# A change to a kernel

A Trainium2 kernel in Tile. Each change is traced through the code before it is run; then its result is given, and at the end why.

## The inputs

From the reference program:

~~~python
D_MODEL = 2048
BATCH = 1
SEQ = 256
DEPTH = 2
HEAD_DIM = 128
ROPE_THETA = 10000.0
Q_BLK = 128
NSA_HEADS = 8
NSA_KV_HEADS = 2
NSA_GROUP = NSA_HEADS // NSA_KV_HEADS
CMP_LEN = 32
CMP_STRIDE = 16
SEL_LEN = 64
SEL_TOPK = 16
WIN = 512
SEL_FORCE = 1.0e4
SB_HEADS = 8
DIFF_HEADS = 8
LAMBDA_STD = 0.1
N_EVEN = (DEPTH + 1) // 2
N_ODD = DEPTH // 2
DEEPNORM_ALPHA = (2.0 * DEPTH) ** 0.25
DEEPNORM_BETA = (8.0 * DEPTH) ** -0.25
LN_EPS = 1e-5
RMS_EPS = 1e-5
A_Q = NSA_HEADS * HEAD_DIM
A_KV = NSA_KV_HEADS * HEAD_DIM
A_GATES = 3 * NSA_HEADS
B_W = SB_HEADS * HEAD_DIM
EVEN_SIZES = (A_Q, A_KV, A_KV, A_KV, A_KV, A_KV, A_KV, A_GATES, A_Q, B_W, B_W, B_W, B_W)
EVEN_IN = A_Q + 6 * A_KV + A_GATES + A_Q + 4 * B_W
EVEN_OUT = A_Q + B_W
C_W = DIFF_HEADS * 2 * HEAD_DIM
ODD_SIZES = (C_W, C_W, C_W, C_W)
ODD_IN = 4 * C_W
ODD_OUT = C_W
kernel_name = 'hybrid_nsa_stickbreak_diffattn_deepnorm'
_drawn_inputs = setup_inputs
def setup_inputs(seed: int = 0) -> dict:
    key = jax.random.key(seed)
    k = jax.random.split(key, 24)
    nrm = lambda kk, shape, sc: jax.random.normal(kk, shape, jnp.float32) * sc
    d = HEAD_DIM
    return {
        'x': nrm(k[0], (BATCH, SEQ, D_MODEL), 1.0),
        'ev_w_in': nrm(k[1], (N_EVEN, D_MODEL, EVEN_IN), D_MODEL ** -0.5),
        'ev_pe_k': nrm(k[2], (N_EVEN, CMP_LEN, d), 0.1),
        'ev_pe_v': nrm(k[3], (N_EVEN, CMP_LEN, d), 0.1),
        'ev_w1_k': nrm(k[4], (N_EVEN, CMP_LEN * d, d), (CMP_LEN * d) ** -0.5),
        'ev_w2_k': nrm(k[5], (N_EVEN, d, d), d ** -0.5),
        'ev_w1_v': nrm(k[6], (N_EVEN, CMP_LEN * d, d), (CMP_LEN * d) ** -0.5),
        'ev_w2_v': nrm(k[7], (N_EVEN, d, d), d ** -0.5),
        'ev_w_out': nrm(k[8], (N_EVEN, EVEN_OUT, D_MODEL), EVEN_OUT ** -0.5 * DEEPNORM_BETA),
        'ev_ln_g': 1.0 + nrm(k[9], (N_EVEN, D_MODEL), 0.02),
        'ev_ln_b': nrm(k[10], (N_EVEN, D_MODEL), 0.02),
        'od_w_in': nrm(k[11], (N_ODD, D_MODEL, ODD_IN), D_MODEL ** -0.5),
        'od_lq1': nrm(k[12], (N_ODD, d), LAMBDA_STD),
        'od_lk1': nrm(k[13], (N_ODD, d), LAMBDA_STD),
        'od_lq2': nrm(k[14], (N_ODD, d), LAMBDA_STD),
        'od_lk2': nrm(k[15], (N_ODD, d), LAMBDA_STD),
        'od_gn_g': 1.0 + nrm(k[16], (N_ODD, DIFF_HEADS * 2 * d), 0.02),
        'od_w_out': nrm(k[17], (N_ODD, ODD_OUT, D_MODEL), ODD_OUT ** -0.5 * DEEPNORM_BETA),
        'od_ln_g': 1.0 + nrm(k[18], (N_ODD, D_MODEL), 0.02),
        'od_ln_b': nrm(k[19], (N_ODD, D_MODEL), 0.02),
    }
def setup_inputs(seed=0):
    import zlib
    import numpy as np
    out = dict(_drawn_inputs(seed))
    spreads = {}
    factors = {'ev_pe_k': 8.0,
     'ev_pe_v': 8.0,
     'ev_w1_k': 7.295,
     'ev_w2_k': 7.713,
     'ev_ln_g': 2.714,
     'od_lq1': 3.571,
     'od_lk1': 3.935,
     'od_lq2': 5.347,
     'od_lk2': 5.36,
     'od_gn_g': 8.0,
     'od_ln_g': 2.843,
     'od_ln_b': 2.913}
    for name, (base, spread) in spreads.items():
        noise = np.random.default_rng([zlib.crc32(name.encode()), seed]).standard_normal(out[name].shape)
        drawn = base * np.exp(spread * noise) if base else spread * noise
        out[name] = __import__('jax').numpy.asarray(drawn.astype(out[name].dtype))
    for name, factor in factors.items():
        out[name] = (out[name] * factor).astype(out[name].dtype)
    return out
~~~

## The kernel

This version passes the check below.

~~~python
import math
from contextlib import ExitStack
import numpy as np
import concourse.bass as bass
import concourse.tile as tile
from concourse import mybir
from concourse._compat import with_exitstack
F32 = mybir.dt.float32
F32R = mybir.dt.float32r
AF = mybir.ActivationFunctionType
ALU = mybir.AluOpType
P = 128
SEQ = 256
DM = 2048
NK = DM // P
HD = 128
NT = SEQ // P
SCALE = HD ** -0.5
BIG = 1.0e30
ALPHA = 4.0 ** 0.25
LN_EPS = 1e-5
RMS_EPS = 1e-5
LAMBDA_INIT = 0.8 - 0.6 * math.exp(-0.3)
NCMP = 15
STACK = 64 + NCMP
N_WARM = 9
LIMIT = 2
_SIZES = (1024, 256, 256, 256, 256, 256, 256, 24, 1024, 1024, 1024, 1024, 1024)
_NAMES = ("qa", "kc", "vc", "ks", "vs", "kw", "vw", "ga", "gate_a", "qb", "kb", "vb", "gate_b")
_OFF = dict(zip(_NAMES, np.cumsum((0,) + _SIZES[:-1]).tolist()))
EV_WS = (["kc", "vc", "ks", "kw"], "qa", "qb", "kb", "gate_a", "gate_b")
EV_XS_W = 390
_CW = (("cosq", 256), ("sinq", 256), ("cosk", 256), ("sink", 256), ("mpos", 256), ("mneg", 256),
       ("mcmp", 30), ("rowv", 2), ("ident", 128))
_CO = {}
_o = 0
for _n, _w in _CW:
    _CO[_n] = (_o, _w)
    _o += _w
NCST = _o
def _constants():
    pos = np.arange(SEQ, dtype=np.float32)
    inv = np.float32(10000.0) ** (-np.arange(0, HD, 2, dtype=np.float32) / np.float32(HD))
    ang = (pos[:, None] * inv[None, :]).astype(np.float32)
    cos = np.cos(ang).T.astype(np.float32)
    sin = np.sin(ang).T.astype(np.float32)
    c = np.zeros((P, NCST), np.float32)
    def put(name, a):
        o, w = _CO[name]
        c[:, o:o + w] = a
    cc = np.concatenate([cos, cos], 0)
    ss = np.concatenate([sin, -sin], 0)
    put("cosq", cc * np.float32(-SCALE))
    put("sinq", ss * np.float32(-SCALE))
    put("cosk", cc)
    put("sink", ss)
    q = np.arange(P)[:, None]
    k = np.arange(P)[None, :]
    z = np.zeros((P, P), np.float32)
    put("mpos", np.concatenate([z, np.where(k > q, BIG, 0.0)], 1))
    put("mneg", np.concatenate([z, np.where(k >= q, -BIG, 0.0)], 1))
    t = np.arange(SEQ).reshape(NT, P).T[:, :, None]
    n = np.arange(NCMP)[None, None, :]
    put("mcmp", np.where(16 * n + 31 > t, BIG, 0.0).reshape(P, 30))
    put("rowv", np.where(t[:, :, 0] >= 31, 1.0, 0.0))
    put("ident", np.eye(P))
    return c
@with_exitstack
def hybrid_trunk(ctx: ExitStack, tc: tile.TileContext, a):
    nc = tc.nc
    PS = bass.MemoryType.PSUM
    cpool = ctx.enter_context(tc.tile_pool(name="cpool", bufs=1))
    wpool = ctx.enter_context(tc.tile_pool(name="wpool", bufs=1))
    upool = ctx.enter_context(tc.tile_pool(name="upool", bufs=1))
    work = ctx.enter_context(tc.tile_pool(name="work", bufs=1))
    small = ctx.enter_context(tc.tile_pool(name="small", bufs=4))
    pp = ctx.enter_context(tc.tile_pool(name="pp", bufs=1, space=PS))
    NU = 28
    NW = 12
    def unit(name, shape, dt=F32):
        return upool.tile([P] + list(shape), dt, tag="unit", bufs=NU, name=name)
    def wk(name, shape, parts=P, dt=F32):
        return work.tile([parts] + list(shape), dt, tag="w", bufs=NW, name=name)
    def acc(name):
        return pp.tile([P, 512], F32, tag="acc", bufs=4, name=name)
    def ps_s(name):
        return pp.tile([P, 512], F32, tag="m", bufs=4, name=name)
    def ps_t(name):
        return pp.tile([P, 512], F32, tag="m", bufs=4, name=name)
    def ps_o(name):
        return pp.tile([P, 512], F32, tag="m", bufs=4, name=name)
    zero = cpool.tile([P, 512], mybir.dt.bfloat16, name="zero")
    nc.vector.memset(zero, 0.0)
    idle = ps_o("idle")
    for _ in range(N_WARM):
        nc.tensor.matmul(idle, zero[:, :P], zero, start=True, stop=True)
    def split(h, l, src):
        nc.scalar.copy(h, src)
        nc.vector.tensor_sub(l, src, h.bitcast(F32))
    def mm3(o, lhs, rhs, start, stop):
        (ah, al), (bh, bl) = lhs, rhs
        nc.tensor.matmul(o, ah, bh, start=start, stop=False, skip_group_check=True)
        nc.tensor.matmul(o, ah, bl, start=False, stop=False, skip_group_check=True)
        nc.tensor.matmul(o, al, bh, start=False, stop=stop, skip_group_check=True)
    def raw_tile(n):
        return wpool.tile([P, 2048], F32, tag="wr", bufs=3, name="wr")[:, :n]
    def part(name, n):
        return wpool.tile([P, 1024], F32R, tag=name, bufs=4, name=name)[:, :n]
    def unit_part(name, n):
        return unit(name, [1024], F32R)[:, :n]
    def load_split(src, n, alloc=part, pieces=None, m=1):
        raw = raw_tile(n)
        if not pieces:
            nc.sync.dma_start(raw, src)
        out = []
        for s in range(2):
            h, l = alloc("wh", n // 2), alloc("wl", n // 2)
            w = n // 2 // m
            for j in range(m):
                d = slice((m * s + j) * w, (m * s + j + 1) * w)
                if pieces:
                    pieces(m * s + j)
                    nc.sync.dma_start(raw[:, d], src[:, d])
                split(h[:, j * w:(j + 1) * w], l[:, j * w:(j + 1) * w], raw[:, d])
            out.append((h, l))
        return out
    staged = []
    def tick():
        for g in staged[:LIMIT]:
            if next(g, g) is g:
                staged.remove(g)
    def drain():
        while staged:
            tick()
    def ws_block(src, ps, xx, low_first):
        parts = load_split(src.rearrange("p k c -> p (k c)"), 2048)
        h, l = ([z.rearrange("p (k c) -> p k c", c=P) for z in zs] for zs in zip(*parts))
        runs = [(h, ps, slice(0, 2 * SEQ)), (l, ps[:, :SEQ], slice(0, SEQ))]
        if low_first:
            runs.reverse()
        for r, (w, o, cs) in enumerate(runs):
            for k in range(NK):
                nc.tensor.matmul(o, w[k // 8][:, k % 8], xx(k)[:, cs], start=(r + k == 0), stop=(r == 1 and k == NK - 1),
                                 skip_group_check=True)
    def ws_pair(src, i, name, xx):
        out = wk("wsum", [2, SEQ])
        for c in range(2):
            ps = acc(f"{name}{c}")
            ws_block(src[i + c], ps, xx, c == 1)
            nc.scalar.copy(out[:, c], ps[:, SEQ:])
            nc.vector.tensor_add(out[:, c], out[:, c], ps[:, :SEQ])
            tick()
        return out
    def xs_parts(src, w, kc, alloc=part, pieces=None, m=1):
        return load_split(src[:, 4 * kc:4 * kc + 4, :].rearrange("p k c -> p (k c)"), 4 * w, alloc, pieces, m)
    def xs_mm(o, t, parts, half, k0, w, xh, xl, start, stop, c0=0):
        h, l = (p.rearrange("p (k c) -> p k c", c=w) for p in parts[half])
        s = slice(t * P, (t + 1) * P)
        cs = slice(c0, c0 + o.shape[1])
        for j in range(2):
            k = k0 + 2 * half + j
            nc.tensor.matmul(o, xh(k)[:, s], h[:, j, cs], start=(start and j == 0), stop=False)
            nc.tensor.matmul(o, xh(k)[:, s], l[:, j, cs], start=False, stop=False)
            nc.tensor.matmul(o, xl(k)[:, s], h[:, j, cs], start=False, stop=(stop and j == 1))
    def xs_group(src, w, name, xh, xl):
        ps = [acc(f"{name}{t}") for t in range(NT)]
        for kc in range(4):
            parts = xs_parts(src, w, kc)
            for t, half in [(t, half) for t in range(NT) for half in range(2)]:
                xs_mm(ps[t][:, :w], t, parts, half, 4 * kc, w, xh, xl, kc + half == 0, kc + half == 4)
            tick()
        return ps
    def xs_apart(src, name, xh, xl, in_units, orders, ready, n_last=1, m=1):
        parts = [None] * 4
        for t in range(NT):
            n = n_last if t == NT - 1 else 1
            for c in range(n):
                w = 512 // n
                ps = acc(f"{name}{t}{c}")
                for i, kc in enumerate(orders[t]):
                    if parts[kc] is None:
                        parts[kc] = xs_parts(src, 512, kc, unit_part if kc in in_units else part, m=m)
                    for half in range(2):
                        xs_mm(ps[:, :w], t, parts[kc], half, 4 * kc, 512, xh, xl, i + half == 0, i + half == 4, c * w)
                    tick()
                ready(t, c * w, ps[:, :w])
    cst = cpool.tile([P, NCST], F32, name="cst")
    sml = cpool.tile([P, 112], F32, name="sml")
    def C(name):
        o, w = _CO[name]
        return cst[:, o:o + w]
    def new_lhs(name):
        return [unit(f"{name}{i}", [2, 2, SEQ], F32R) for i in range(8)]
    def lhs_of(parts):
        return [lambda k, j=j: parts[k // 2][:, k % 2, j, :] for j in range(2)]
    def both_of(parts):
        return lambda k: parts[k // 2][:, k % 2].rearrange("p j t -> p (j t)")
    def two(parts, j, i):
        return parts[i][:, :, j, :]
    xT = new_lhs("xT")
    xh, xl = lhs_of(xT)
    xx = both_of(xT)
    xraw = [unit("xraw", [4, SEQ]) for _ in range(4)]
    def load_x(i, k, n):
        nc.sync.dma_start(xraw[i][:, k:k + n], a["xT"][:, 4 * i + k:4 * i + k + n, :])
    def split_x(i, k, n):
        xr = xraw[i][:, k:k + n]
        m = min(n, 2)
        for j in range(0, n, m):
            u, b = divmod(4 * i + k + j, 2)
            split(two(xT, 0, u)[:, b:b + m], two(xT, 1, u)[:, b:b + m], xr[:, j:j + m])
    def first_groups(srcs, w):
        ps = [[acc(f"ev0_{t}") for t in range(NT)], [ps_o(f"ev1_{t}") for t in range(NT)]]
        for kc in range(4):
            n = 1 if kc == 0 else 2
            raws = [raw_tile(4 * w) for _ in srcs]
            for k0 in range(0, 4, n):
                load_x(kc, k0, n)
                if k0 % 2 == 0:
                    hl = [(part("wh", 2 * w), part("wl", 2 * w)) for _ in srcs]
                for g, src in enumerate(srcs):
                    begin = kc + k0 + g == 0
                    (nc.scalar if begin else nc.sync).dma_start(
                        raws[g][:, k0 * w:(k0 + n) * w],
                        src[:, 4 * kc + k0:4 * kc + k0 + n, :].rearrange("p k c -> p (k c)"))
                    if begin:
                        nc.scalar.preload_act_table_set("natural_log_exp_and_others")
                split_x(kc, k0, n)
                for g in range(len(srcs)):
                    h, l = (z[:, (k0 % 2) * w:(k0 % 2 + n) * w] for z in hl[g])
                    split(h, l, raws[g][:, k0 * w:(k0 + n) * w])
                    for t in range(NT):
                        s = slice(t * P, (t + 1) * P)
                        for j in range(n):
                            k = 4 * kc + k0 + j
                            o, cs = ps[g][t][:, :w], slice(j * w, (j + 1) * w)
                            nc.tensor.matmul(o, xh(k)[:, s], h[:, cs], start=(k == 0), stop=False)
                            nc.tensor.matmul(o, xh(k)[:, s], l[:, cs], start=False, stop=False)
                            nc.tensor.matmul(o, xl(k)[:, s], h[:, cs], start=False, stop=(k == NK - 1))
        return ps
    first = first_groups([a["ev_xs"][0], a["ev_xs"][1]], EV_XS_W)
    ident = C("ident")
    rst1 = cpool.tile([P, 2, 256], F32, name="rst1")
    rst0 = cpool.tile([P, 2, 128], F32, name="rst0")
    for r in (rst1, rst0):
        nc.gpsimd.memset(r, 1.0)
        nc.gpsimd.memset(r[:, :, r.shape[2] - 1:], 0.0)
    rst = (rst0, rst1)
    nlam = cpool.tile([P, 1], F32, name="nlam")
    gn1 = cpool.tile([P, NK], F32, name="gn1")
    def load_constants():
        nc.sync.dma_start(cst, a["cst"])
        nc.sync.dma_start(sml, a["sml"])
        lqk = wk("lqk", [4, HD])
        nc.sync.dma_start(lqk, bass.AP(tensor=a["lqk"].tensor, offset=a["lqk"].offset, ap=[[0, P], [HD, 4], [1, HD]]))
        lsum = cpool.tile([P, 4], F32, name="lsum")
        ljunk = wk("ljunk", [HD])
        for i in range(2):
            nc.vector.scalar_tensor_tensor(ljunk, lqk[:, 2 * i], 1.0, lqk[:, 2 * i + 1], op0=ALU.mult, op1=ALU.mult,
                                           accum_out=lsum[:, i:i + 1])
        nc.scalar.activation(lsum[:, 2:4], lsum[:, 0:2], AF.Exp)
        nc.vector.scalar_tensor_tensor(nlam, lsum[:, 3:4], LAMBDA_INIT, lsum[:, 2:3], op0=ALU.subtract, op1=ALU.subtract)
        nc.vector.tensor_scalar(gn1, sml[:, 64:80], 1.0 - LAMBDA_INIT, None, op0=ALU.mult)
    def rope(ps, cos, sin, out):
        t1 = wk("rope1", [2, SEQ])
        t2 = wk("rope2", [2, SEQ])
        bc = lambda x: x[:, None, :].to_broadcast([x.shape[0], 2, SEQ])
        nc.vector.tensor_mul(t1, ps, bc(cos))
        nc.vector.tensor_mul(t2[0:64], ps[64:128], bc(sin[64:128]))
        nc.vector.tensor_mul(t2[64:128], ps[0:64], bc(sin[0:64]))
        nc.vector.tensor_add(out, t1, t2)
    def log_sigmoid_parts(g, w, tag):
        e = wk(tag, [512])[:, :w]
        nc.scalar.activation(e, g, AF.Abs)
        nc.scalar.activation(e, e, AF.Exp, scale=-1.0)
        nc.scalar.activation(e, e, AF.Ln, bias=1.0)
        return e
    def sigmoid_from(g, w):
        e = log_sigmoid_parts(g, w, "sg_e")
        nc.vector.scalar_tensor_tensor(e, g, 0.0, e, op0=ALU.min, op1=ALU.subtract)
        nc.scalar.activation(e, e, AF.Exp)
        return e
    def silu(g, w):
        e = sigmoid_from(g, w)
        s = wk("silu", [512])[:, :w]
        nc.vector.tensor_mul(s, e, g)
        return s
    def rsqrt(out, v, n, name):
        y = small.tile([P, n], F32, name=name + "y")
        u = small.tile([P, n], F32, name=name + "u")
        nc.scalar.activation(y, v, AF.Ln)
        nc.scalar.activation(y, y, AF.Exp, scale=-0.5)
        nc.vector.tensor_mul(u, y, y)
        nc.vector.tensor_mul(u, u, v)
        nc.vector.tensor_scalar(u, u, -0.5, 1.5, op0=ALU.mult, op1=ALU.add)
        nc.vector.tensor_mul(out, u, y)
    def softmax_rows(ps, n, mask, name):
        sm = wk(name, [2, 256])
        st = small.tile([P, 6], F32, name=name + "st")
        for c in range(2):
            nc.vector.tensor_tensor_reduce(out=sm[:, c, :n], in0=ps[:, c, :], in1=mask[:, 256 - n:], op0=ALU.add,
                                           op1=ALU.min, scale=1.0, scalar=3.0e38, accum_out=st[:, c:c + 1])
        for c in range(2):
            nc.scalar.activation(sm[:, c, :n], sm[:, c, :n], AF.Exp, scale=-1.0, bias=st[:, c:c + 1],
                                 accum_out=st[:, 2 + c:3 + c])
        nc.vector.reciprocal(st[:, 4:6], st[:, 2:4])
        return sm, st[:, 4:6]
    def transposed(p, t, ps):
        for k in range(t + 1):
            o = (t + k) * P
            nc.tensor.transpose(ps[:, o:o + P], p[:, k * P:(k + 1) * P], ident)
    def add_pv(o, v, pT, start, stop):
        nc.tensor.matmul(o, v(0), pT[:, 0:256], start=start, stop=False, skip_group_check=True)
        nc.tensor.matmul(o[:, P:], v(1), pT[:, 256:384], start=False, stop=stop, skip_group_check=True)
    ws, xs = a["ev_ws"], a["ev_xs"]
    vsw = [unit(f"vsw{i}", [NT, 512], F32R) for i in range(2)]
    vb = [unit(f"vb{i}", [NT, 512]) for i in range(2)]
    gat = cpool.tile([P, NT, 24], F32, name="gat")
    for g in range(4):
        if g == 2:
            load_constants()
        ps = first[g] if g < 2 else xs_group(xs[g], EV_XS_W, f"ev{g}_", xh, xl)
        for t in range(NT):
            if g == 0:
                s = sigmoid_from(ps[t][:, :24], 24)
                nc.vector.tensor_copy(gat[:, t], s)
            c0 = 24 if g == 0 else 0
            while c0 < EV_XS_W:
                d = EV_XS_W * g + c0 - 24
                n = min(EV_XS_W - c0, 512 - d % 512)
                dst = slice(d % 512, d % 512 + n)
                if d < 512:
                    split(vsw[0][:, t, dst], vsw[1][:, t, dst], ps[t][:, c0:c0 + n])
                else:
                    nc.scalar.copy(vb[d // 512 - 1][:, t, dst], ps[t][:, c0:c0 + n])
                c0 += n
    gv = gat.rearrange("p t (h b) -> p t h b", b=3)
    gcmp = cpool.tile([P, NT, 8], F32, name="gcmp")
    nc.vector.tensor_mul(gcmp, gv[:, :, :, 0], C("rowv")[:, :, None].to_broadcast([P, NT, 8]))
    kvT = unit("kvT", [2, 2, SEQ])
    for i in range(2):
        ps = ws_pair(ws, 2 * i, f"kc{i}", xx)
        nc.scalar.copy(kvT[:, i], ps)
    kr = [unit(f"kr{i}", [2, 2, SEQ], F32R) for i in range(2)]
    for i in range(2):
        ps = ws_pair(ws, 4 + 2 * i, f"kr{i}", xx)
        k = wk("kr", [2, SEQ])
        rope(ps, C("cosk"), C("sink"), k)
        split(kr[0][:, :, i, :], kr[1][:, :, i, :], k)
    kcmpT = cpool.tile([P, 2, NCMP], F32, name="kcmpT")
    vcmp = cpool.tile([STACK, 2, HD], F32R, name="vcmp")
    pcTs = unit("pcT", [2, 2 * SEQ], F32R)
    pcT = [pcTs[:STACK, j] for j in range(2)]
    for z in (vcmp.rearrange("p h n -> p (h n)"), *pcT):
        nc.vector.tensor_copy(z, zero[:STACK, :z.shape[1]])
    made = set()
    def compress(i):
        blk = unit("blk", [32, 30])
        base = kvT[:, i, 0, 0:1]
        src = bass.AP(tensor=base.tensor, offset=base.offset,
                      ap=[list(base.ap[0]), [1, 32], [SEQ, 2], [16, NCMP]])
        pe = sml[:, 32 * i:32 * i + 32]
        nc.vector.tensor_add(blk.rearrange("p l (h n) -> p l h n", h=2), src,
                             pe[:, :, None, None].to_broadcast([P, 32, 2, NCMP]))
        w1s = []
        def load_w1(c):
            w1s.append([unit("w1", [8, HD]) for _ in range(2)])
            for j in range(2):
                nc.sync.dma_start(w1s[c][j], a["w1"][i, :, 16 * c + 8 * j:16 * c + 8 * j + 8, :])
        yield
        load_w1(0)
        yield
        load_w1(1)
        ps = ps_s("cmp1")
        for c, w1 in enumerate(w1s):
            for l2 in range(16):
                l = 16 * c + l2
                j = l % 4
                nc.tensor.matmul(ps[32 * j:32 * j + 30, :HD], blk[:, l, :], w1[l2 // 8][:, l2 % 8, :],
                                 start=(l < 4), stop=(l >= 28), skip_group_check=True)
        hs = wk("cmph", [HD])
        h4 = wk("cmph4", [4, HD], 30)
        for j in range(4):
            nc.vector.tensor_copy(h4[:, j], ps[32 * j:32 * j + 30, :HD])
        nc.vector.tensor_add(h4[:, 0:2], h4[:, 0:2], h4[:, 2:4])
        nc.vector.tensor_add(h4[:, 0], h4[:, 0], h4[:, 1])
        e = h4[:, 2]
        nc.scalar.activation(e, h4[:, 0], AF.Abs)
        nc.scalar.activation(e, e, AF.Exp, scale=-1.0)
        nc.scalar.activation(e, e, AF.Ln, bias=1.0)
        nc.vector.scalar_tensor_tensor(e, h4[:, 0], 0.0, e, op0=ALU.min, op1=ALU.subtract)
        nc.scalar.activation(e, e, AF.Exp)
        nc.vector.tensor_mul(hs[:30], h4[:, 0], e)
        for _ in range(2):
            yield
        pt = ps_t("cmpt")
        nc.tensor.transpose(pt[:, :30], hs[:30], ident[:30, :30])
        hT = wk("cmphT", [30])
        nc.vector.tensor_copy(hT, pt[:, :30])
        w2 = wk("w2", [HD])
        nc.sync.dma_start(w2, a["w2"][i])
        yield
        ps2 = ps_s("cmp2")
        if i == 0:
            nc.tensor.matmul(ps2[:, :30], w2, hT, start=True, stop=True)
            nc.vector.tensor_copy(kcmpT.rearrange("p h n -> p (h n)"), ps2[:, :30])
        else:
            for h in range(2):
                nc.tensor.matmul(ps2[:NCMP, h * HD:(h + 1) * HD], hT[:, h * NCMP:(h + 1) * NCMP], w2,
                                 start=True, stop=True)
            v = vcmp.rearrange("p h n -> p (h n)")
            split(v[0:NCMP], v[64:64 + NCMP], ps2[:NCMP, :256])
            nc.scalar.copy(v[32:32 + NCMP], ps2[:NCMP, :256])
        made.add(i)
    oT = new_lhs("oT")
    hold = {}
    def held(i):
        if i // 2 not in hold:
            hold[i // 2] = unit("hold", [4, SEQ])
        return hold[i // 2][:, 2 * (i % 2):2 * (i % 2) + 2]
    def nsa_proj(i):
        ps = ws_pair(ws, 8 + 2 * i, f"qa{i}", xx)
        qc = wk("qc", [2, SEQ])
        nc.scalar.activation(qc, ps, AF.Copy, scale=-SCALE)
        qr = wk("qr", [2, SEQ])
        rope(ps, C("cosq"), C("sinq"), qr)
        qs = unit("qs", [2, 2, SEQ], F32R)
        split(qs[:, 0], qs[:, 1], qr)
        return qc, qs
    def nsa_attn(i, qc, qs):
        while 0 not in made:
            yield
        kv = i // 2
        sc = ps_s("sc")
        scv = sc[:, :60].rearrange("p (h t n) -> p h t n", h=2, t=NT)
        for h in range(2):
            for t in range(NT):
                nc.tensor.matmul(scv[:, h, t, :], qc[:, h, t * P:(t + 1) * P], kcmpT[:, kv, :], start=True, stop=True)
        pc = small.tile([P, 4, NCMP], F32, name="pc", bufs=2)
        stc = small.tile([P, 12], F32, name="stc")
        m2 = C("mcmp")[:, None, :].to_broadcast([P, 2, 30])
        nc.vector.tensor_add(pc.rearrange("p (h t) n -> p h (t n)", h=2), sc[:, :60].rearrange("p (h x) -> p h x", h=2), m2)
        bc4 = lambda x: x[:, :, None].to_broadcast([P, 4, NCMP])
        nc.vector.tensor_reduce(stc[:, 0:4], pc, op=ALU.min, axis=mybir.AxisListType.X)
        nc.vector.tensor_sub(pc, pc, bc4(stc[:, 0:4]))
        nc.scalar.activation(pc, pc, AF.Exp, scale=-1.0)
        nc.vector.tensor_reduce(stc[:, 4:8], pc, op=ALU.add, axis=mybir.AxisListType.X)
        nc.vector.reciprocal(stc[:, 8:12], stc[:, 4:8])
        nc.vector.tensor_mul(stc[:, 8:12].rearrange("p (h t) -> p h t", h=2),
                             stc[:, 8:12].rearrange("p (h t) -> p h t", h=2),
                             gcmp[:, :, 2 * i:2 * i + 2].rearrange("p t h -> p h t"))
        nc.vector.tensor_mul(pc, pc, bc4(stc[:, 8:12]))
        def scores(h):
            hh = 2 * i + h
            out = []
            for t in range(NT):
                n = (t + 1) * P
                s = ps_s("ss")[:, :2 * n].rearrange("p (b n) -> p b n", b=2)
                mm3(s, [qs[:, j, h, t * P:(t + 1) * P] for j in range(2)], [z[:, kv, :, :n] for z in kr], True, True)
                p, r = softmax_rows(s, n, C("mpos"), "sm")
                nc.vector.tensor_mul(r, r, gv[:, t, hh, 1:3])
                for b in range(2):
                    nc.vector.tensor_scalar(p[:, b, :n], p[:, b, :n], r[:, b:b + 1], None, op0=ALU.mult)
                out.append(p)
            return out
        def turned(h, p):
            p0, p1 = ps_t("pT0").rearrange("p (b q) -> p b q", b=2), ps_t("pT1")[:, :256].rearrange("p (b q) -> p b q", b=2)
            for b in range(2):
                nc.tensor.transpose(p0[:, b, :P], p[0][:, b, :P], ident)
                nc.tensor.transpose(p0[:, b, P:], p[1][:, b, :P], ident)
                nc.tensor.transpose(p1[:, b], p[1][:, b, P:], ident)
            split(pk0[0][:, :, h], pk0[1][:, :, h], p0)
            split(pk1[0][:, :, h], pk1[1][:, :, h], p1)
        p0 = scores(0)
        yield
        yield
        tc_ = ps_t("tcmp")
        for x in range(4):
            nc.tensor.transpose(tc_[:NCMP, x * P:(x + 1) * P], pc[:, x, :], ident)
        pT = pcT[i % 2]
        split(pT[0:NCMP], pT[32:32 + NCMP], tc_[:NCMP, :])
        nc.scalar.copy(pT[64:64 + NCMP], tc_[:NCMP, :])
        pk0 = [unit(f"pk0{j}", [2, 2, SEQ], F32R) for j in range(2)]
        pk1 = [wk(f"pk1{j}", [2, 2, P], P, F32R) for j in range(2)]
        turned(0, p0)
        p1 = scores(1)
        yield
        yield
        turned(1, p1)
        yield
        while 1 not in made:
            yield
        po = ps_o("po")
        late = po.rearrange("p (h t) -> p h t", h=2)[:, :, P:]
        v = lambda k, b: [z[:, k, b * 256 + kv * HD:b * 256 + (kv + 1) * HD] for z in vsw]
        for b in range(2):
            mm3(po, v(0, b), [z[:, b].rearrange("p h q -> p (h q)") for z in pk0], b == 0, False)
            mm3(late, v(1, b), [z[:, b] for z in pk1], False, False)
        nc.tensor.matmul(po, vcmp[:, kv], pT, start=False, stop=True, skip_group_check=True)
        po = po.rearrange("p (h t) -> p h t", h=2)
        nc.scalar.copy(held(i), po)
    def sb_proj(i):
        ps = ws_pair(ws, 16 + 2 * i, f"qb{i}", xx)
        qb = wk("qc", [2, SEQ])
        nc.scalar.activation(qb, ps, AF.Copy, scale=SCALE)
        ps = ws_pair(ws, 24 + 2 * i, f"kb{i}", xx)
        kb = wk("qr", [2, SEQ])
        nc.scalar.copy(kb, ps)
        ks = unit("ks", [2, 2, SEQ], F32R)
        split(ks[:, 0], ks[:, 1], kb)
        q1 = wk("q1", [2, 2, P], P, F32R)
        split(q1[:, 0], q1[:, 1], qb[:, :, P:])
        return qb, kb, q1, ks
    def sb_attn(i, qb, kb, q1, ks):
        a = []
        for t in range(NT):
            n = (t + 1) * P
            zp = ps_s("sz")[:, :2 * n]
            for h in range(2):
                o = zp[:, h * n:(h + 1) * n]
                if t == 0:
                    nc.tensor.matmul(o, qb[:, h, :P], kb[:, h, :P], start=True, stop=True)
                else:
                    mm3(o, [q1[:, j, h] for j in range(2)], [ks[:, j, h] for j in range(2)], True, True)
            z = wk("sbz", [512])[:, :2 * n]
            z3 = z.rearrange("p (h n) -> p h n", h=2)
            nc.vector.tensor_add(z3, zp.rearrange("p (h n) -> p h n", h=2),
                                 C("mneg")[:, None, 256 - n:].to_broadcast([P, 2, n]))
            e = log_sigmoid_parts(z, 2 * n, "sbe")
            nc.vector.scalar_tensor_tensor(e, z, 0.0, e, op0=ALU.max, op1=ALU.add)
            cum = wk("sbc", [512])[:, :2 * n]
            nc.vector.tensor_tensor_scan(cum[:, ::-1], rst[t].rearrange("p h n -> p (h n)")[:, ::-1], e[:, ::-1], 0.0,
                                         op0=ALU.mult, op1=ALU.add)
            nc.vector.tensor_sub(z, z, cum)
            nc.scalar.activation(z, z, AF.Exp)
            a.append(z3)
        yield
        yield
        aT = []
        for h in range(2):
            pT = ps_t(f"pTb{h}")
            for t in range(NT):
                transposed(a[t][:, h], t, pT)
            pTs = wk(f"pTs{h}", [384])
            nc.scalar.copy(pTs, pT[:, :384])
            aT.append(pTs)
        yield
        po = ps_o("po").rearrange("p (h t) -> p h t", h=2)
        for h in range(2):
            hh = 2 * i + h
            v = lambda k: vb[hh // 4][:, k, hh % 4 * HD:(hh % 4 + 1) * HD]
            add_pv(po[:, h, :], v, aT[h], True, True)
        nc.scalar.copy(held(4 + i), po)
    def gate_pair(i):
        ps = ws_pair(ws, 32 + 2 * i, f"gate{i}", xx)
        s = silu(ps.rearrange("p c t -> p (c t)"), 512)
        nc.vector.tensor_mul(s, s, held(i).rearrange("p c t -> p (c t)"))
        split(two(oT, 0, i), two(oT, 1, i), s.rearrange("p (c t) -> p c t", c=2))
    steps = [(nsa_proj, nsa_attn, i) for i in range(4)] + [(sb_proj, sb_attn, i) for i in range(4)]
    for n, (proj, attn, i) in enumerate(steps):
        now = proj(i)
        if n < 2:
            staged.append(compress(n))
        if n == 0:
            first = now
        elif n == 1:
            staged.append(attn(0, *first))
            staged.append(attn(1, *now))
        else:
            staged.append(attn(i, *now))
    for i in range(8):
        gate_pair(i)
    def cols(halves, c):
        return halves[c // 2][:, c % 2 * 512:(c % 2 + 1) * 512]
    def load_gb(g_src, b_src):
        gb = []
        for src in (g_src, b_src):
            us = [unit("lngb", [1024]) for _ in range(2)]
            for j in range(2):
                nc.sync.dma_start(us[j], src[j * 1024:(j + 1) * 1024].partition_broadcast(P))
            gb.append(us)
        return gb
    def out_layer(wout, lhs, resid, name, finish, g=None, n_last=1):
        oh, ol = lhs_of(lhs)
        stats = [small.tile([P, 8, 6], F32, name=f"bn{t}", bufs=2) for t in range(NT)]
        count = [0] * NT
        def ready(c, t, c0, ps):
            n = ps.shape[1]
            r = cols(resid[t], c)[:, c0:c0 + n]
            nc.vector.scalar_tensor_tensor(r, r, ALPHA, ps, op0=ALU.mult, op1=ALU.add)
            nc.vector.bn_stats(stats[t][:, count[t]], r)
            count[t] += 1
            end = c == 3 and c0 + n == 512
            if end:
                mv = small.tile([P, 8], F32, name="mv")
                nc.vector.bn_aggr(mv[:, 0:2], stats[t][:, :count[t]])
                mean, var, y, ve, u, rstd, nmr = (mv[:, j:j + 1] for j in range(7))
                nc.scalar.activation(y, var, AF.Ln, bias=eps)
                nc.vector.tensor_scalar(ve, var, LN_EPS, None, op0=ALU.add)
                nc.scalar.activation(y, y, AF.Exp, scale=-0.5)
                nc.vector.scalar_tensor_tensor(u, y, ve, y, op0=ALU.mult, op1=ALU.mult)
                nc.vector.scalar_tensor_tensor(nmr, mean, -1.0, y, op0=ALU.mult, op1=ALU.mult)
                nc.vector.tensor_scalar(u, u, -0.5, 1.5, op0=ALU.mult, op1=ALU.add)
                nc.vector.tensor_mul(nmr, nmr, u)
                nc.vector.tensor_mul(rstd, u, y)
            if g is not None:
                nc.vector.tensor_mul(r, r, cols(g, c)[:, c0:c0 + n])
            if end:
                f = finish(t, rstd, nmr)
                next(f)
                staged.append(f)
        for c in range(3):
            ps = xs_group(wout[c], 512, f"{name}{c}_", oh, ol)
            for t in range(NT):
                ready(c, t, 0, ps[t])
        xs_apart(wout[3], f"{name}3_", oh, ol, (0, 1), ((0, 1, 2, 3), (2, 3, 0, 1)),
                 lambda t, c0, ps: ready(3, t, c0, ps), n_last)
    eps = cpool.tile([P, 1], F32, name="eps")
    nc.vector.memset(eps, LN_EPS)
    resid = []
    for t in range(NT):
        x = [unit(f"x{t}", [1024]) for _ in range(2)]
        for j in range(2):
            nc.sync.dma_start(x[j], a["x"][t * P:(t + 1) * P, j * 1024:(j + 1) * 1024])
        resid.append(x)
    yT = new_lhs("yT")
    def normalise(t, scale, bias):
        for c in range(4):
            r = cols(resid[t], c)
            nc.scalar.activation(r, r, AF.Identity, scale=scale, bias=bias)
        yield
        ts = slice(t * P, (t + 1) * P)
        for c in range(4):
            pt = ps_t("yt")
            y = wk("yt", [4, P])
            for k in range(4):
                nc.tensor.transpose(pt[:, k * P:(k + 1) * P], cols(resid[t], c)[:, k * P:(k + 1) * P], ident)
            for k in range(4):
                j = 4 * c + k
                nc.vector.tensor_scalar(y[:, k], pt[:, k * P:(k + 1) * P], sml[:, 80 + j:81 + j], sml[:, 96 + j:97 + j],
                                        op0=ALU.mult, op1=ALU.add)
            for j in range(2):
                split(two(yT, 0, 2 * c + j)[:, :, ts], two(yT, 1, 2 * c + j)[:, :, ts], y[:, 2 * j:2 * j + 2])
            yield
    out_layer(a["ev_wo"], oT, resid, "eo", normalise)
    yh, yl = lhs_of(yT)
    yy = both_of(yT)
    ws, xs = a["od_ws"], a["od_xs"]
    v1 = [[unit(f"v1_{g}", [NT, 512], F32R) for _ in range(2)] for g in range(4)]
    xs_apart(xs[0], "odv0_", yh, yl, (2, 3), ((0, 1, 2, 3),) * 2, lambda t, c0, ps: split(*[z[:, t] for z in v1[0]], ps), m=2)
    def scale_resid(g, b):
        for c in range(4):
            for t in range(NT):
                r = cols(resid[t], c)
                nc.vector.tensor_mul(r, r, cols(g, c))
                nc.vector.tensor_add(r, r, cols(b, c))
                yield
    staged.append(scale_resid(*load_gb(a["ev_g"], a["ev_b"])))
    for g in range(1, 4):
        ps = xs_group(xs[g], 512, f"odv{g}_", yh, yl)
        for t in range(NT):
            split(*[z[:, t] for z in v1[g]], ps[t])
    o1 = []
    rms = cpool.tile([P, 8, NT], F32, name="rms")
    def diff_proj(h):
        ps = ws_pair(ws, 4 * h, f"q{h}", yy)
        q = wk("qr", [2, SEQ])
        rope(ps, C("cosq"), C("sinq"), q)
        ps = ws_pair(ws, 4 * h + 2, f"k{h}", yy)
        k = wk("qc", [2, SEQ])
        rope(ps, C("cosk"), C("sink"), k)
        ks = unit("ks", [2, 2, SEQ], F32R)
        split(ks[:, 0], ks[:, 1], k)
        q1 = wk("q1", [2, 2, P], P, F32R)
        split(q1[:, 0], q1[:, 1], q[:, :, P:])
        return q, k, q1, ks
    def diff_attn(h, q, k, q1, ks):
        yield
        ps_ = []
        for t in range(NT):
            n = (t + 1) * P
            s = ps_s("sd")[:, :2 * n].rearrange("p (b n) -> p b n", b=2)
            for c in range(2):
                if t == 0:
                    nc.tensor.matmul(s[:, c], q[:, c, :P], k[:, c, :P], start=True, stop=True)
                else:
                    mm3(s[:, c], [q1[:, j, c] for j in range(2)], [ks[:, j, c] for j in range(2)], True, True)
            p, r = softmax_rows(s, n, C("mpos"), "sm")
            nc.vector.tensor_mul(r[:, 1:2], r[:, 1:2], nlam)
            nc.scalar.activation(p[:, 1, :n], p[:, 1, :n], AF.Copy, scale=r[:, 1:2])
            nc.vector.scalar_tensor_tensor(p[:, 0, :n], p[:, 0, :n], r[:, 0:1], p[:, 1, :n], op0=ALU.mult, op1=ALU.add)
            ps_.append(p[:, 0])
        yield
        yield
        aT = ps_t("aT")
        for t in range(NT):
            transposed(ps_[t], t, aT)
        aTs = [wk(f"aTs{j}", [384], P, F32R) for j in range(2)]
        split(*aTs, aT[:, :384])
        yield
        po = ps_o("po").rearrange("p (t e) -> p t e", t=NT)
        vv = lambda kt: [z[:, kt, (h % 2) * 256:(h % 2) * 256 + 256] for z in v1[h // 2]]
        aa = lambda j: [z[:, j * P:(j + 1) * P] for z in aTs]
        mm3(po[:, 0], aa(0), vv(0), True, True)
        mm3(po[:, 1], aa(1), vv(0), True, False)
        mm3(po[:, 1], aa(2), vv(1), False, True)
        if h % 2 == 0:
            o1.append(unit("o1", [NT, 512]))
        o = o1[-1][:, :, (h % 2) * 256:(h % 2) * 256 + 256]
        nc.vector.tensor_copy(o, po)
        ss = small.tile([P, NT], F32, name="ss")
        for t in range(NT):
            sq = wk("sq", [256])
            nc.scalar.activation(sq, po[:, t], AF.Square, accum_out=ss[:, t:t + 1])
        nc.vector.tensor_scalar(ss, ss, 1.0 / 256.0, RMS_EPS, op0=ALU.mult, op1=ALU.add)
        rsqrt(rms[:, h], ss, NT, "rms")
    for h in range(8):
        staged.append(diff_attn(h, *diff_proj(h)))
    oT = new_lhs("oT1")
    def gate_group(g):
        ps = xs_group(xs[4 + g], 512, f"odg{g}_", yh, yl)
        sg = []
        for t in range(NT):
            s = silu(ps[t], 512)
            for j in range(2):
                sl = slice(j * 256, j * 256 + 256)
                nc.vector.scalar_tensor_tensor(s[:, sl], o1[g][:, t, sl], rms[:, 2 * g + j, t:t + 1], s[:, sl],
                                               op0=ALU.mult, op1=ALU.mult)
            sg.append(s)
        return sg
    def gate_out(g, sg):
        yield
        for j in range(2):
            pt = ps_t("ot").rearrange("p (b t) -> p b t", b=2)
            for b in range(2):
                for t in range(NT):
                    c = 2 * j + b
                    nc.tensor.transpose(pt[:, b, t * P:(t + 1) * P], sg[t][:, c * P:(c + 1) * P], ident)
            for b in range(2):
                c = 2 * j + b
                gs = gn1[:, 4 * g + c:4 * g + c + 1]
                h, l = (two(oT, z, 2 * g + j)[:, b] for z in range(2))
                nc.scalar.activation(h, pt[:, b], AF.Copy, scale=gs)
                nc.vector.scalar_tensor_tensor(l, pt[:, b], gs, h.bitcast(F32),
                                               op0=ALU.mult, op1=ALU.subtract)
    for g in range(4):
        staged.append(gate_out(g, gate_group(g)))
    drain()
    g, b = load_gb(a["od_g"], a["od_b"])
    def store(t, scale, bias):
        last = t == NT - 1
        us = [None] * 4
        if last:
            us = [None, ps_s("u1"), ps_s("u2"), ps_t("u3")]
            diag = wk("diag", [P])
            for c in range(1, 4):
                nc.tensor.matmul(us[c], ident, cols(b, c), start=True, stop=False)
            nc.vector.tensor_scalar(diag, ident, bias, None, op0=ALU.mult)
            for c in range(1, 4):
                nc.tensor.matmul(us[c], diag, cols(g, c), start=False, stop=True)
        yield
        for c in range(4):
            r = cols(resid[t], c)
            u = us[c]
            if u is None:
                u = wk("u", [512])
                nc.vector.scalar_tensor_tensor(u, cols(g, c), bias, cols(b, c), op0=ALU.mult, op1=ALU.add)
            n = 256 if last and c in (0, 3) else 512
            for j in range(0, 512, n):
                nc.vector.scalar_tensor_tensor(r[:, j:j + n], r[:, j:j + n], scale, u[:, j:j + n],
                                               op0=ALU.mult, op1=ALU.add)
                nc.sync.dma_start(a["out"][t * P:(t + 1) * P, c * 512 + j:c * 512 + j + n], r[:, j:j + n])
            yield
    out_layer(a["od_wo"], oT, resid, "oo", store, g, 2)
    drain()
def _layout(x, ev_w_in, ev_pe_k, ev_pe_v, ev_w1_k, ev_w2_k, ev_w1_v, ev_w2_v, ev_w_out, ev_ln_g, ev_ln_b,
            od_w_in, od_lq1, od_lk1, od_lq2, od_lk2, od_gn_g, od_w_out, od_ln_g, od_ln_b):
    f = lambda z: np.ascontiguousarray(np.asarray(z))
    def grouped(w, width):
        n = w.shape[1] // width
        return f(w.reshape(NK, P, n, width).transpose(2, 1, 0, 3))
    x = np.asarray(x)[0]
    w = np.asarray(ev_w_in)[0]
    col = lambda n: w[:, _OFF[n]:_OFF[n] + _SIZES[_NAMES.index(n)]]
    ws_cols = [col(n) for n in ("kc", "vc", "ks", "kw", "qa", "qb", "kb", "gate_a", "gate_b")]
    xs_cols = [col(n) for n in ("ga", "vs", "vw", "vb")]
    wo = np.asarray(od_w_in)[0]
    q, k, v, g = (wo[:, i * DM:(i + 1) * DM] for i in range(4))
    qk = np.concatenate([q.reshape(DM, 8, 256), k.reshape(DM, 8, 256)], axis=2).reshape(DM, 2 * DM)
    return {
        "x": f(x),
        "xT": f(x.T.reshape(NK, P, SEQ).transpose(1, 0, 2)),
        "cst": _constants(),
        "sml": f(np.concatenate([np.asarray(ev_pe_k)[0].T, np.asarray(ev_pe_v)[0].T,
                                 np.asarray(od_gn_g)[0].reshape(NK, P).T,
                                 np.asarray(ev_ln_g)[0].reshape(NK, P).T,
                                 np.asarray(ev_ln_b)[0].reshape(NK, P).T], axis=1)),
        "lqk": f(np.concatenate([np.asarray(z) for z in (od_lq1, od_lk1, od_lq2, od_lk2)], axis=0)),
        "ev_ws": grouped(np.concatenate(ws_cols, axis=1), P),
        "ev_xs": grouped(np.concatenate(xs_cols, axis=1), EV_XS_W),
        "w1": f(np.stack([np.asarray(z)[0].reshape(32, P, HD).transpose(1, 0, 2) for z in (ev_w1_k, ev_w1_v)])),
        "w2": f(np.stack([np.asarray(z)[0] for z in (ev_w2_k, ev_w2_v)])),
        "ev_wo": grouped(np.asarray(ev_w_out)[0], 512),
        "ev_g": f(np.asarray(ev_ln_g)[0]),
        "ev_b": f(np.asarray(ev_ln_b)[0]),
        "od_ws": grouped(qk, P),
        "od_xs": grouped(np.concatenate([v, g], axis=1), 512),
        "od_wo": grouped(np.asarray(od_w_out)[0], 512),
        "od_g": f(np.asarray(od_ln_g)[0]),
        "od_b": f(np.asarray(od_ln_b)[0]),
    }
def build(arrays):
    import concourse.bacc as bacc
    nc = bacc.Bacc("TRN2", target_bir_lowering=False, num_devices=1)
    aps = {n: nc.dram_tensor(f"in_{n}_dram", v.shape, mybir.dt.from_np(v.dtype), kind="ExternalInput").ap()
           for n, v in arrays.items()}
    aps["out"] = nc.dram_tensor("out_0_dram", (SEQ, DM), F32, kind="ExternalOutput").ap()
    with tile.TileContext(nc) as tc:
        hybrid_trunk(tc, aps)
    return nc
def kernel(**inputs):
    from concourse.bass_utils import run_bass_kernel_spmd as run
    arrays = _layout(**inputs)
    nc = build(arrays)
    r = run(nc, [{f"in_{n}_dram": v for n, v in arrays.items()}], core_ids=[0])
    return r.results[0]["out_0_dram"].reshape(1, SEQ, DM)
~~~

## The check

Each version is built for the chip and then run in the instruction-level simulator with its race detector on. The run must end, and the outputs must be finite and agree with the reference within bounds. A version can fail by a data race, a semaphore race, a deadlock, NaN or inf, wrong values, a read of memory that it has not written, or a refusal by the build. The simulator fills memory that was never written with NaN and refuses most reads of bytes that still belong to an earlier tile. Tile gives a tile its slot at its first write; tiles of one tag take their slots in the order in which the code first writes them, while other ready work may be reordered; a deadlock over slots is found when the kernel is built. The race detector takes semaphore waits and drains, with what follows from them, as order. Queue order serves between TensorE's matmuls and transposes, except in the row-tile case below; on another engine it does not order a compute instruction's write after an earlier compute instruction's read, whatever the distance. It also counts as data races, when nothing orders them, two engines on one PSUM bank and 32-partition quadrant, reads included; two matmuls from different row tiles of one tiling mode into one bank and quadrant; and two Pool instructions in which different Q7 cores both read or both write the same 16 partitions, the cores being counted from each operand's start partition. A wait on an engine's compute instruction covers its earlier compute instructions. Most reads of SBUF or PSUM bytes last written under another tensor's name are refused, padding included.

## Change 1, to the kernel above

~~~diff
--- before.py
+++ after.py
@@ -75,8 +75,8 @@
     work = ctx.enter_context(tc.tile_pool(name="work", bufs=1))
     small = ctx.enter_context(tc.tile_pool(name="small", bufs=4))
     pp = ctx.enter_context(tc.tile_pool(name="pp", bufs=1, space=PS))
-    NU = 28
-    NW = 12
+    NU = 27
+    NW = 10
     def unit(name, shape, dt=F32):
         return upool.tile([P] + list(shape), dt, tag="unit", bufs=NU, name=name)
     def wk(name, shape, parts=P, dt=F32):
~~~

### Trace

1. The diff has one hunk with two constants.
   - `NU = 28` becomes 27: SBUF tag "unit", 4 KiB per slot per partition.
   - `NW = 12` becomes 10: SBUF tag "w", 2 KiB per slot.
   - No shape, index, PSUM tag or operand changes. SBUF use falls by 8 KiB, so space closes.

2. Is a "unit" peak above 27?
   - Nearest sum, first `out_layer`: oT 8, `resid` 4, `in_units` (0, 1) 8 and yT 8 give 28.
   - In the second pass the order is (2,3,0,1), and `normalise` adds two yT tiles per tick. Two ticks in, the count is 8+4+8+4 = 24. The third tick follows kc 0, which frees four: 22.
   - At the third nsa projection pair, 16 lasting tiles, three qs, one blk and four w1 give 24.
   - The first odd group has yT 8, resid 4, v1 2 and eight parts: 22, or 26 with four lngb.
   - The last layer has 8+4+4+8 = 24. NU = 27 closes.

3. Tag "w" follows `ws_pair`, which ticks twice, each tick stepping `staged[:2]`.
   - compress(0) ends at the second tick of step n=3. compress(1) ends at the second tick of n=4's first pair.
   - attn 0 therefore runs `scores(0)` in n=4's first tick. It runs `turned(0, p0)` and `scores(1)` in the first tick of the second pair, where attn 1 starts.
   - Live then: qc2, qc3, qb, wsum, two pk1, and four sm. That is 10.

4. Next comes `kb = wk("qr", [2, SEQ])`, an eleventh tile whose copy also reads wsum. Is this already a deadlock?
   - Other ready work may go ahead. `turned(1, p1)` of attn 0 writes only tag "m" tiles and pk0/pk1 tiles that already have slots, so it can free two sm. kb gets a slot.
   - This suspicion closes, and it shows that code-order liveness alone is too strict.

5. n=5 is followed with that freedom.
   - At attn 1's `scores(1)`, live are qc2, qc3, qb0, kb0, q1_0, wsum and four pk1: 10. Attn 0's `po` matmuls need only an "m" slot and free two pk1, so both sm fit.
   - qb1 is then an eleventh. Attn 1's `turned(1)` frees two sm.
   - Attn 2 frees qc2 and takes two sm, and attn 1's `po` frees two pk1.
   - n=5 ends with qc3, qb0, kb0, q1_0, qb1, kb1, q1_1 and two sm: 9.

6. n=6, first pair: wsum makes 10.
   - Tick, attn 2: `turned(0, p0)` frees two sm, then `split(pk1[0]..., p1)` takes two pk1. Live: qc3, six sb tiles, wsum, two pk1. That is 10, all full.
   - `scores(1)` now needs two sm, both held until `turned(1, p1)`.

7. What can free slots ahead?
   - wsum is last read by the copy into qb2, a later "w" tile, so it is held.
   - pk1 is last read by attn 2's `po`, which also needs the second `turned`, which needs both sm.
   - The six sb tiles wait for `sz` tiles, later in tag "m" than attn 2's `pT0` and `pT1`.
   - qc3 can go: attn 3's `sc` matmuls are ready, with `ssC0`, `ssC1` and `sc` in three of four "m" slots. That slot serves attn 2's sm for t=0.
   - The sm for t=1 still has no slot.

8. Could the t=0 sm leave early?
   - Its last readers are the transposes `p0[:, b, :P]` for b=0 and b=1. Between them in code stands `nc.tensor.transpose(p0[:, b, P:], p[1][:, b, :P], ident)`, which reads the missing t=1 tile and writes the same bank.
   - If writes to that bank keep code order, the b=1 transpose waits for the missing tile and the cycle is closed: the t=1 sm needs a slot, the slot needs the t=0 sm's release, and that needs a transpose of the t=1 sm.
   - Only hoisting the b=1 transpose over the b=0 one escapes. The pages' bank-level dependencies make that unlikely; the printed lines do not settle it.

9. Does the same place close with 12 slots? Ten plus two sm is 12. Attn 3's qc3 release gives one sm, and `turned(1)` of attn 2 frees two for the other. It closes, so the count agrees with the passing constant.

10. Remaining places.
    - n=7 with three sb sets is tight, but `sz` matmuls free qb and kb early.
    - Odd layers hold four tiles per head and lag little.
    - Reuse stays under generated waits, so no race or stale read arises from fewer slots.

11. The one fault met is the slot cycle on "w" at attn 2's `scores(1)` in n=6, found when the kernel is built. "unit" at 27 is harmless. The forecast is a deadlock, with a small chance that transpose reordering rescues it.

Verdict before the run: it deadlocks (chance of passing: 14 in 100).

### Result

The version deadlocked.

~~~text
DeadlockException: Deadlock detected!
Tile sm_2466 (needed by I-2468, InstCustomDveAnt from kernel.py::301) is waiting for a slot of tag 'w' of pool 'work' (bufs=10); all of that tag's slots are held by pk10_2434, pk11_2435, q1_2033, q1_2375, qc_1840, qc_2207, qr_2028, qr_2370, sm_2452, wsum_2378.
Tile kb30_2898 (needed by I-2909, InstMatmult from kernel.py::143) is waiting for a slot of tag 'acc' of pool 'pp' (bufs=4); all of that tag's slots are held by kb20_2567, kb21_2676, qb30_2746, qb31_2835.
Tile wh_3051 (needed by I-3053, InstTensorCopy from kernel.py::98) is waiting for a slot of tag 'wh' (without tag= or offset=, a tile's tag is its name) of pool 'wpool' (bufs=4); all of that tag's slots are held by wh_2901, wh_2905, wh_2990, wh_2994.
Tile wr_3290 (needed by I-3291, InstDMACopy from kernel.py::114) is waiting for a slot of tag 'wr' (without tag= or offset=, a tile's tag is its name) of pool 'wpool' (bufs=3); all of that tag's slots are held by wr_3049, wr_3138, wr_3201.
If the tiles on a line above must be live at the same time, raise bufs= for their tag or give some of them another tag.
  line 824, in kernel: nc = build(arrays)
  line 818, in build: with tile.TileContext(nc) as tc:
~~~

## Trying a fix

Step 6 of the trace found this place, and step 8 the reason that it stays shut. `sm_2466` is the t=1 tile of attn 2's `scores(1)`; `pk10_2434`, `pk11_2435`, `sm_2452`, `wsum_2378` and six stick-breaking tiles hold all 10 slots. `NW = 10` set it off; the repair must supply two slots.

~~~diff
--- before.py
+++ after.py
@@ -482,5 +482,6 @@
         nc.scalar.copy(pT[64:64 + NCMP], tc_[:NCMP, :])
         pk0 = [unit(f"pk0{j}", [2, 2, SEQ], F32R) for j in range(2)]
-        pk1 = [wk(f"pk1{j}", [2, 2, P], P, F32R) for j in range(2)]
+        pk1u = unit("pk1", [2, 2, 2, P], F32R)
+        pk1 = [pk1u[:, j] for j in range(2)]
         turned(0, p0)
         p1 = scores(1)
~~~

Both `pk1` parts fill one 4 KiB "unit" slot, and each attention takes two "w" tiles fewer. Attn 2's and attn 3's `scores(1)` then need 10, where `NW = 11` alone would meet 12 at attn 3. "unit" stays near 26 of 27. The risk is n=7: the second `sbc` counts 11, and fits only if the t=0 transposes into `pTb0` and `pTb1` go ahead and free the first `sbz`. That readiness makes a pass likely. Chance of passing: 76 in 100.

The patched version passed the check.

The pass at `NU = 27` and `NW = 10` confirms that two slots fewer per NSA attention suffice on "w" and that "unit" carries the `pk1` tile; it was not run on a chip. The patch cures the fault and keeps both cuts, giving up one "unit" slot while `pk1` lives. "each attention takes two "w" tiles fewer" is too wide: `sb_attn` and `diff_attn` have no `pk1`. The counts for `NW = 11` and n=7 were not tested alone.

## Why change 1 failed

The rule that decides is that tiles of one tag get their slots at first write, in code order. A holder makes room only if its last reader neither needs a tile still waiting nor is ordered behind an instruction that does. It comes from the check's description. Before the change, `NW = 12` protected these lines: both softmax tiles fitted beside the ten live before them. The message's lines on other tags look like work stalled behind this one (likely).

On a chip. The build stops while the instructions are being ordered, so no program exists and nothing reaches a chip.

The trace in hindsight. The forecast was right; steps 6 and 7 decided it.

One false detail is in step 7: "`ssC0`, `ssC1` and `sc` in three of four "m" slots". The code has no `ssC0` or `ssC1`; both score tiles are `ps_s("ss")`, while `sc` is attn 3's own tile. The count of three stands.

Step 8 left open whether a hoisted transpose could free the t=0 sm. That tile is still among the printed holders, so it was not freed.

Step 2's closing of "unit" at 27 is borne out by the patched version, which puts one more tile there per NSA attention. Its sum at "the third nsa projection pair" is misplaced, without effect on the forecast: only two qs are written before that pair's ticks, and three qs stand beside one blk and compress(1)'s four w1 only at the next pair, n=3.

The failing build did not settle step 10's remarks on n=7 and the odd layers; the patched version builds through both with 10 slots. Of the four tiles that `diff_proj` hands on, q, k and `q1` are of tag "w", while `ks` is a "unit" tile.

To carry over. When a shared tag's `bufs` is cut under staggered generators, list the live tiles at each tick in code order, then ask of each holder whether its last reader, or an instruction ordered before that reader, needs a later tile of the same tag or of another full one.
